# A change to a kernel

A Trainium2 kernel in Tile. Each change is traced through the code before it is run; then its result is given, and at the end why.

## The inputs

From the reference program:

~~~python
D_MODEL = 1024
BATCH = 1
SEQ = 512
DEPTH = 1
HEAD_DIM = 64
BLOCK = 128
EPS = 1e-6
NEG_INF = -1e30
SWA_Q_HEADS = 8
SWA_KV_HEADS = 2
SWA_WINDOW = 128
DIL_PATTERNS = ((128, 1), (512, 4), (2048, 16))
N_DIL = 3
DIL_HEADS = 4
SSM_GROUP = 16
SSM_GROUPS = 32
SSM_WIDTH = SSM_GROUP * SSM_GROUPS
SSM_STATE = 64
DT_MIN = 1e-3
DT_MAX = 1e-1
N_BRANCH = 3
FFN_DIM = 2816
CONV_WIDTH = 3
A_Q = SWA_Q_HEADS * HEAD_DIM
A_KV = SWA_KV_HEADS * HEAD_DIM
B_Q = N_DIL * DIL_HEADS * HEAD_DIM
B_KV = DIL_HEADS * HEAD_DIM
GATE_W = N_BRANCH * D_MODEL
IN_SPLITS = (A_Q, A_KV, A_KV, B_Q, B_KV, B_KV, SSM_WIDTH, GATE_W)
IN_WIDTH = A_Q + 2 * A_KV + B_Q + 2 * B_KV + SSM_WIDTH + GATE_W
kernel_name = "hybrid_swa_dilated_s5_gated_block"
~~~

The reference program's inputs, by name, type and shape:

~~~text
x: float32 [1, 512, 1024]
norm_mix: float32 [1, 1024]
w_in: float32 [1, 1024, 5632]
attn_sinks: float32 [1, 8]
ssm_lambda_re: float32 [1, 32, 64]
ssm_lambda_im: float32 [1, 32, 64]
ssm_log_dt: float32 [1, 32]
ssm_b_re: float32 [1, 32, 64, 16]
ssm_b_im: float32 [1, 32, 64, 16]
ssm_c_re: float32 [1, 32, 16, 64]
ssm_c_im: float32 [1, 32, 16, 64]
ssm_d: float32 [1, 512]
w_glu: float32 [1, 512, 512]
b_glu: float32 [1, 512]
w_branch_a: float32 [1, 512, 1024]
w_branch_b: float32 [1, 256, 1024]
w_branch_c: float32 [1, 512, 1024]
w_out: float32 [1, 1024, 1024]
norm_ffn: float32 [1, 1024]
w_up: float32 [1, 1024, 5632]
conv_w: float32 [1, 3, 5632]
conv_b: float32 [1, 5632]
w_down: float32 [1, 2816, 1024]
norm_final: float32 [1024]
~~~

## The kernel

This version passes the check below. Parts that the changes do not touch are left out, as marked.

~~~python
import math
from contextlib import ExitStack
import concourse.bass as bass
import concourse.tile as tile
from concourse import mybir
from concourse._compat import with_exitstack
from concourse.masks import make_identity
F32 = mybir.dt.float32
F32R = mybir.dt.float32r
I32 = mybir.dt.int32
AF = mybir.ActivationFunctionType
ALU = mybir.AluOpType
AX = mybir.AxisListType
NWARM = 32
AUX_FIRST = (7, 11, 15, 19, 33, 35)
T = 512
DM = 1024
KD = DM // 128
NT = T // 128
FF = 2816
NF = FF // 128
EPS = 1e-6
NEG = -1e30
SCALE = 0.125
C_QA, C_KA, C_VA, C_QD, C_KD, C_VD, C_U, C_G = 0, 512, 640, 768, 1536, 1792, 2048, 2560
@with_exitstack
def hybrid_block(
    ctx: ExitStack,
    tc: tile.TileContext,
    x, norm_mix, w_in, attn_sinks, lam_re, lam_im, log_dt, b_re, b_im, c_re, c_im, d_skip,
    w_glu, b_glu, w_branch_a, w_branch_b, w_branch_c, w_out, norm_ffn, w_up, conv_w, conv_b,
    w_down, norm_final, out,
):
    nc = tc.nc
    V, S, G, PE, SY = nc.vector, nc.scalar, nc.gpsimd, nc.tensor, nc.sync
    ctx.enter_context(tc.manual_schedule())
    const = ctx.enter_context(tc.tile_pool(name="const", bufs=1))
    st = ctx.enter_context(tc.tile_pool(name="st", bufs=4))
    hp_ = ctx.enter_context(tc.tile_pool(name="hT", bufs=1))
    yp = ctx.enter_context(tc.tile_pool(name="y8k", bufs=3))
    sl = ctx.enter_context(tc.tile_pool(name="sl", bufs=46))
    dr = ctx.enter_context(tc.tile_pool(name="dr", bufs=2, space=bass.MemoryType.DRAM))
    psp = ctx.enter_context(tc.tile_pool(name="psp", bufs=2, space=bass.MemoryType.PSUM))
    PSB = {"mm": 2, "sc": 2, "pt": 2, "o": 2}
    def slot(shape, dt=F32, name="s"):
        return sl.tile(shape, dt, tag="s", name=name)
    def y8(shape, dt=F32, name="y"):
        return yp.tile(shape, dt, tag="y8", name=name)
    def bank(tag, shape=(128, 512), name=None):
        return psp.tile(list(shape), F32, tag=tag, bufs=PSB[tag], name=name or tag)
    def cst(shape, name, dt=F32):
        return const.tile(shape, dt, name=name)
    def copy_act(o, i, scale=None):
        if scale is None:
            S.activation(o, i, AF.Copy)
        else:
            S.activation(o, i, AF.Copy, scale=scale)
    class Chunk:
        def __init__(self, loads, pieces):
            self.loads, self.defs, self.p = loads, pieces, {}
            self.own = pieces[0][2] is not None
        def load(self):
            self.raw = st.tile([128, 2048], F32, tag="raw", bufs=2, name="raw")
            for dst, src in self.loads:
                SY.dma_start(dst(self.raw), src)
        def split(self, i, hi_eng=None, lo_eng=None):
            shape, pairs, mk = self.defs[i]
            hi, lo = (mk or piece)(shape, "whi"), (mk or piece)(shape, "wlo")
            for view, src in pairs:
                r = src(self.raw)
                if hi_eng is None:
                    copy_act(view(hi), r)
                else:
                    hi_eng.tensor_copy(view(hi), r)
                (lo_eng or V).tensor_tensor(view(lo), r, view(hi).bitcast(F32), op=ALU.subtract)
            self.p[i] = (hi, lo)
    def piece(shape, tag):
        return st.tile(shape, F32R, tag=tag, name=tag)
    def full(t):
        return t
    def cols(w, c0, nl=1):
# ... lines 82 to 89 left out
        c.get = lambda k, a: tuple(t[:, k % 4, a * 128:a * 128 + 128] for t in c.p[k // 4])
        return c
    def qcols(w, cc):
        def v(r):
            return r[:, :].rearrange("p (k g n) -> p k g n", g=2, n=128)
        def src(r, i, j):
            return v(r)[:, 4 * i:4 * i + 4].rearrange("p k g (j d) -> p k j g d", j=2)[:, :, j, :, :]
        loads = []
        for g in range(2):
            c0 = C_QA + g * 256 + cc * 128
            loads.append((lambda r, g=g: v(r)[:, :, g, :],
                          w.rearrange("(k p) n -> p k n", p=128)[:, :, c0:c0 + 128]))
        c = Chunk(loads, [([128, 4, 2, 2, 64],
                           [(lambda t, j=j: t[:, :, j, :, :], lambda r, i=i, j=j: src(r, i, j)) for j in range(2)],
                           None) for i in range(2)])
        c.get = lambda k, a: tuple(t[:, k % 4, a, :, :].rearrange("p g d -> p (g d)") for t in c.p[k // 4])
        return c
    def rows(nk, n, loads):
        pc = 1024 // nk
        def v(r):
            return r[:, :].rearrange("p (k n) -> p k n", n=n)
        c = Chunk([(lambda r, d=d: d(v(r)), s) for d, s in loads],
                  [([128, nk, pc], [(lambda t: t[:, :, :], lambda r, i=i: v(r)[:, :, i * pc:(i + 1) * pc])], None)
                   for i in range(n // pc)])
        def get(k, a):
            o = a * 128 % pc
            return tuple(t[:, k, o:o + 128] for t in c.p[a * 128 // pc])
        c.get = get
        return c
    def krows(w, k0, nk, c0, mk=None):
        def v(r):
            return r[:, 0:nk * 512].rearrange("p (k n) -> p k n", n=512)
        c = Chunk([(v, w.rearrange("(k p) n -> p k n", p=128)[:, k0:k0 + nk, c0:c0 + 512])],
                  [([128, 2, 512], [(lambda t: t[:, :, :], lambda r, i=i: v(r)[:, 2 * i:2 * i + 2, :])], None)
                   for i in range(nk // 2)] if mk is None else
                  [([128, 1, 512], [(lambda t: t[:, :, :], lambda r, i=i: v(r)[:, i:i + 1, :])], mk)
                   for i in range(nk)])
# ... lines 127 to 132 stand in the diff
        PE.matmul(ps, wh, xl, start=False, stop=False)
        PE.matmul(ps, wl, xh, start=False, stop=last)
    def mm3m(ps, xh, xl, w, first, last):
        wh, wl = w
        PE.matmul(ps, xh, wh, start=first, stop=False)
        PE.matmul(ps, xh, wl, start=False, stop=False)
        PE.matmul(ps, xl, wh, start=False, stop=last)
    def tile_mm(ps, w, c, nk, act, o=slice(0, T)):
        for k in range(nk):
            xh, xl = act(k)
            mm3(ps[:, o], w.get(k, c), xh[:, o], xl[:, o], k == 0, k == nk - 1)
    units = []
    early = {}
    later = []
    plan = {}
    def add(chunk, fn):
        units.append((chunk, fn))
        return len(units) - 1
    def before(u, *fns):
        plan.setdefault(u, []).extend(fns)
    def run(first, live):
        order, start, last = [], [], {}
        for u, (c, _) in enumerate(units):
            if id(c) not in last:
                order.append(c)
                start.append(u)
            last[id(c)] = u
        state = {"loaded": 1, "live": live}
        done = [0] * len(order)
# ... lines 162 to 167 stand in the diff
            if ci >= len(order):
                return
            c = order[ci]
            while done[ci] < min(n, len(c.defs)):
                if not c.own:
                    if state["live"] == 4:
                        return
                    state["live"] += 1
# ... lines 176 to 182 stand in the diff
            ci = order.index(c)
            cur = max(cur, ci)
            split_to(ci, 99)
            assert done[ci] == len(c.defs)
            fs = plan.get(u, []) + later
            later.clear()
            if u in AUX_FIRST:
                for f in fs:
                    f()
                fs = []
            if cur + 1 < len(order):
                left = len(order[cur + 1].defs) - done[cur + 1]
                split_to(cur + 1, done[cur + 1] - (-left // (start[cur + 1] - u)))
            for c2, n in early.get(u, []):
                split_to(order.index(c2), n)
            for f in fs:
                f()
            fn()
            if last[id(c)] == u and not c.own:
                state["live"] -= len(c.defs)
    queue = []
    deferring = [False]
    def emit(fn):
        if deferring[0]:
            queue.append(fn)
        else:
            fn()
    def pump(n):
        for _ in range(min(n, len(queue))):
            queue.pop(0)()
    def ts(o, i, s1, op0, s2=None, op1=None):
        if op1 is None:
            emit(lambda: V.tensor_scalar(o, i, s1, None, op0=op0))
        else:
            emit(lambda: V.tensor_scalar(o, i, s1, s2, op0=op0, op1=op1))
        return o
    def stt(o, a, s, b, op0, op1):
        emit(lambda: V.scalar_tensor_tensor(o, a, s, b, op0=op0, op1=op1))
        return o
    def tt(o, a, b, op, eng=None):
        emit(lambda: (eng or V).tensor_tensor(o, a, b, op=op))
        return o
    mhalf, epsv = cst([128, 1], "mhalf"), cst([128, 1], "epsv")
    V.memset(mhalf, -0.5)
    V.memset(epsv, EPS)
    warm = cst([128, 1], "warm")
    S.activation(warm, mhalf, AF.Tanh)
    ident = cst([128, 128], "ident")
    make_identity(nc, ident)
    xa = [y8([128, 2, DM], name=f"x{i}") for i in range(2)]
    def load_x(t):
        SY.dma_start(xa[t // 2][:, t % 2, :], x[0, t * 128:(t + 1) * 128, :])
# ... lines 235 to 255 left out
    for tl, src in zip(braw, (b_re, b_im)):
        SY.dma_start(tl, src.rearrange("o (q g) p h -> (o g p) q h", g=2))
    craw = [slot([128, 4, 2, 64], name="craw") for _ in range(2)]
    for tl, src in zip(craw, (c_re, c_im)):
# ... lines 260 to 263 left out
    hT = [hp_.tile([128, KD, T], F32R, tag=n, name=n) for n in ("hTh", "hTl")]
# ... lines 265 to 267 left out
        G.tensor_tensor(dst, dst, mhalf.to_broadcast(list(dst.shape)), op=ALU.pow)
    def to_hT(pair, xs, gcol, dst, tags, hook=lambda: None):
        for kk in range(KD // 2):
# ... lines 271 to 285 left out
    def square1(t):
        junk = st.tile([128, DM], F32, tag="whi", name="junk")
# ... lines 288 to 290 left out
    def scale1(t):
        xv, rs = xa[t // 2][:, t % 2, :], stat[:, 4 + t:5 + t]
# ... lines 293 to 309 left out
        for kind, ks in ((0, range(KD)), (2, range(kh)), (1, range(KD)), (2, range(kh, KD))):
# ... lines 311 to 347 left out
    MUL, ADD, SUB = ALU.mult, ALU.add, ALU.subtract
# ... lines 349 to 454 left out
        for _ in range(6):
# ... lines 456 to 472 left out
        W.append(y8([128, 2, 4, 16, 16], name="W"))
        wt.extend(slot([128, 2, 16, 16], name="wt") for _ in range(2))
        cmul([W[0][:, i, 3] for i in range(2)], [b[:, :, :] for b in braw], [bc(fr), bc(fi)],
             [t[:, i] for t in wt for i in range(2)])
        for tau in (2, 1, 0):
# ... lines 478 to 490 left out
        DI.append(slot([128, 16, 32], name="DI"))
# ... lines 492 to 496 left out
    def ssm_cpow():
        Vw.append(y8([128, 2, 4, 16, 16], name="Vw"))
        vt = [slot([128, 2, 16, 16], name="vt") for _ in range(2)]
        prev = V0
        for k in range(4):
            nxt = [Vw[0][:, i, k] for i in range(2)]
# ... lines 503 to 507 left out
    def expand(dst, src, j, scale=None):
# ... lines 509 to 511 left out
    def ssm_bd(j):
        for i in range(2):
            expand(BDs[j % 2][i], W[0][:, i], j)
        US[j] = slot([128, 4, 128], name="us")
        for tau in range(4):
            V.tensor_copy(US[j][32 * tau:32 * tau + 32],
                          uT[0][32 * j:32 * j + 32].rearrange("p t (c a) -> p t c a", a=4)[:, :, :, tau])
    def ssm_inj(j):
        bd = BDs[j % 2]
        INJ[j] = [slot([128, 4, 128], name="inj") for _ in range(2)]
        for i in range(2):
            pb = bank("pt")
            for t in range(4):
                PE.transpose(pb[:, t * 128:(t + 1) * 128],
                             bd[i][:, t].rearrange("p k g h -> p (k g h)"), ident)
            copy_act(INJ[j][i][:, :, :], pb[:, :].rearrange("p (t c) -> p t c", t=4))
        pk = bank("o", (128, 4, 32))
        for t in range(4):
            for i in range(2):
                PE.matmul(pk[:, t, :], bd[i][:, t].rearrange("p k g h -> p (k g h)"),
                          V0b[i][:, 4 * t + j].rearrange("p g h -> p (g h)"), start=(i == 0), stop=(i == 1))
        tz = TZ[j]
        for ti in range(4):
            for to in range(ti + 1, 4):
                b = 3 - (to - ti)
                copy_act(tz[32 * ti:32 * ti + 32, :, to, :], pk[32 * b:32 * b + 32, :, :])
        for ti in range(4):
            tt(tz[32 * ti:32 * ti + 32, :, ti, :], pk[96:128, :, :],
               DI[0][96:128].rearrange("p (t j) c -> p t j c", j=4)[:, :, j, :], ADD)
    def ssm_ob(j):
        for i in range(2):
            expand(OB[j][i], Vw[0][:, i], j, None if i == 0 else -1.0)
    yS = []
    Es, Xs, A4s = {}, {}, {}
    def ssm_e(j):
        def v(tab):
            return tab.rearrange("p (t j) b -> p t j b", j=4)[:, :, j, :]
        b = [v(t)[:, :, None, :].to_broadcast([128, 4, 8, 16]) for t in eb]
        a = [v(t)[:, :, :, None].to_broadcast([128, 4, 8, 16]) for t in ea]
        E = [slot([128, 4, 8, 16], name="E") for _ in range(2)]
        t0 = slot([128, 4, 8, 16], name="et")
        tt(E[0], b[0], a[0], MUL, G)
        tt(t0, b[1], a[1], MUL, G)
        tt(E[0], E[0], t0, SUB, G)
        tt(E[1], b[0], a[1], MUL, G)
        tt(t0, b[1], a[0], MUL, G)
        tt(E[1], E[1], t0, ADD, G)
        Es[j] = [e[:, :, :, :].rearrange("p t a b -> p (t a b)") for e in E]
        A4s[j] = slot([128, 4, 128], name="a4")
        V.tensor_copy(A4s[j], mag4.rearrange("p (t j) -> p t j", j=4)[:, :, j:j + 1].to_broadcast([128, 4, 128]))
        V.memset(A4s[j][:, :, 0:1], 0.0)
    def ssm_m1(j):
        Er, Ei = Es.pop(j)
        s = []
        inj = INJ.pop(j)
        for i in range(2):
            pb = bank("sc", (128, 4, 128))
            for t in range(4):
                PE.matmul(pb[:, t, :], inj[i][:, t, :], US[j][:, t, :], start=True, stop=True)
            s.append(pb[:, :, :].rearrange("p t c -> p (t c)"))
        a, b, zr, zi = (slot([128, 512], name="z")[:, :] for _ in range(4))
        tt(zr, s[0], Er, MUL)
        tt(a, s[1], Ei, MUL)
        tt(zi, s[1], Er, MUL)
        tt(b, s[0], Ei, MUL)
        tt(zr, zr, a, ADD, G)
        tt(zi, zi, b, SUB, G)
        a4 = A4s.pop(j)[:, :, :].rearrange("p t c -> p (t c)")
        V.tensor_tensor_scan(a, a4, zr, 0.0, op0=MUL, op1=ADD)
        V.tensor_tensor_scan(b, a4, zi, 0.0, op0=MUL, op1=ADD)
        yield
        X = [slot([128, 4, 128], name="X") for _ in range(2)]
        x3 = slot([128, 512], name="xt")[:, :]
        def sh(v):
            return v.rearrange("p (t c) -> p t c", c=128)[:, :, 0:127]
        for i in range(2):
            G.memset(X[i][:, :, 0:1], 0.0)
        tt(zr, a, Er, MUL)
        tt(x3, b, Ei, MUL)
        tt(X[0][:, :, 1:128], sh(zr), sh(x3), SUB, G)
        tt(zi, a, Ei, MUL)
        tt(b, b, Er, MUL)
        tt(X[1][:, :, 1:128], sh(zi), sh(b), ADD, G)
        Xs[j] = X
        yield
    def ssm_m2(j):
        if not yS:
            yS.append(y8([128, 4, T], name="yS"))
        X, tz, us, ob = Xs.pop(j), TZ.pop(j), US.pop(j), OB.pop(j)
        py = bank("o", (128, 4, 128))
        for t in range(4):
            PE.matmul(py[:, t, :], tz[:, t].rearrange("p a b -> p (a b)"), us[:, t, :], start=True, stop=False)
            for i in range(2):
                PE.matmul(py[:, t, :], ob[i][:, t].rearrange("p k g h -> p (k g h)"), X[i][:, t, :],
                          start=False, stop=(i == 1))
        for tau in range(4):
            o = yS[0][32 * j:32 * j + 32].rearrange("p t (c a) -> p t c a", a=4)[:, :, :, tau]
            copy_act(o, py[32 * tau:32 * tau + 32])
    def to_nat(src, name, strided=False):
        pb = bank("pt")
        v = src[:, :].rearrange("p (i r) -> p r i", r=4) if strided else src[:, :].rearrange("p (b i) -> p b i", b=4)
        for b in range(4):
            PE.transpose(pb[:, b * 128:(b + 1) * 128], v[:, b, :], ident)
        o = slot([128, 4, 128], name=name)
        copy_act(o, pb[:, :].rearrange("p (b c) -> p b c", b=4))
        return o
    proj = {}
    def proj_unit(chunk, a, key):
        def fn():
            ps = bank("mm")
            tile_mm(ps, chunk, a, KD, h_act)
            proj[key] = slot([128, T], name="pj")
            copy_act(proj[key], ps)
        return add(chunk, fn)
    ya = []
    VA = []
    def attn_a(i):
        nk = 1 if i == 0 else 2
        k0 = 0 if i == 0 else (i - 1) * 128
        mx, nm, l, es = (cst([128, 8], f"{n}{i}") for n in ("mxA", "nmA", "lA", "esA"))
        kA = proj["kA"]
        P = {}
        for jp in range(2):
            pb = [bank("sc", (128, 2, 256)) for _ in range(2)]
            for a in range(2):
                for g in range(2):
                    p = slice(64 * g, 64 * g + 64)
                    PE.matmul(pb[g][:, a, 0:nk * 128], proj["qA", 2 * jp + a][p, i * 128:i * 128 + 128],
                              kA[p, k0:k0 + nk * 128], start=True, stop=True)
            for g in range(2):
                sm = slot([128, 2, 256], name="smA")
                for a in range(2):
                    h = g * 4 + 2 * jp + a
                    P[h] = sm[:, a, 0:nk * 128]
                    V.tensor_tensor_reduce(out=P[h], in0=pb[g][:, a, 0:nk * 128],
                                           in1=maskA[:, 256 - nk * 128:256], scale=1.0, scalar=-3e38,
                                           op0=ADD, op1=ALU.max, accum_out=mx[:, h:h + 1])
            if jp == 0:
                yield
        stt(nm, mx, -SCALE, nsink, MUL, ALU.min)
        tt(es, sink, nm, ADD)
        S.activation(es, es, AF.Exp)
        for h in range(8):
            S.activation(P[h], P[h], AF.Exp, bias=nm[:, h:h + 1], scale=SCALE, accum_out=l[:, h:h + 1])
        tt(l, l, es, ADD)
        V.reciprocal(l, l)
        for h in range(8):
            ts(P[h], P[h], l[:, h:h + 1], MUL)
        yield
        if not ya:
            ya.extend(y8([128, 4, T], F32R, name=f"ya{n}") for n in range(2))
        po = bank("o")
        for kb in range(nk):
# ... lines 665 to 686 left out
        S.activation(a, y, AF.Square, scale=math.sqrt(0.044715))
        stt(a, a, 1.0, y, ADD, MUL)
        yield
        S.activation(a, a, AF.Tanh, scale=GC)
# ... lines 691 to 696 left out
    def glu_unit(chunk, t):
        def fn():
            if not yc:
                yc.extend(y8([128, 4, T], F32R, name=f"yc{i}") for i in range(2))
            ps = bank("mm")
# ... lines 702 to 709 left out
    VB = {}
    def r4(v):
        return v.rearrange("p (i r) -> p r i", r=4)
    def attn_b(hp):
# ... lines 714 to 716 left out
        for ip in range(2):
            pb = [bank("sc", (128, 2, 256)) for _ in range(2)]
            for a in range(2):
                i = 2 * ip + a
                nk, k0 = (1, 0) if i == 0 else (2, (i - 1) * 128)
# ... lines 722 to 725 left out
            for e in range(2):
                sm = slot([128, 2, 256], name="smB0")
                for a in range(2):
                    i = 2 * ip + a
                    nk = 1 if i == 0 else 2
# ... lines 731 to 754 left out
        for g in (1, 2):
# ... lines 756 to 769 left out
            for e in range(2):
                for r in range(4):
                    v = P12[g, e][:, r, :]
                    S.activation(v, v, AF.Exp, bias=nm[:, g, r, e:e + 1], scale=SCALE,
                                 accum_out=l[:, g, r, e:e + 1])
# ... lines 775 to 823 left out
        for kb in range(2):
            pTs = []
            first = 1 if kb == 0 else 0
# ... lines 827 to 846 left out
    def gate_unit(chunk, a, b, d):
        def fn():
            ps = bank("mm")
# ... lines 850 to 860 left out
    def branch_unit(chunk, a, nk, act, b, d):
        def fn():
            ps = bank("mm" if b == 0 or d % 4 < 2 else "o", name="mm")
# ... lines 864 to 878 left out
        copy_act(mh[d], m[d], scale=0.5)
        stt(ml[d], m[d], 0.5, mh[d][:, :].bitcast(F32), MUL, SUB)
    def branch_units(nk, loads, act, b):
        n = 2048 // nk
        us_ = []
        for c in range(DM // n):
            ch = rows(nk, n, loads(c * n, n))
# ... lines 886 to 888 left out
    x1 = []
    acc = {}
    ssq, fss = cst([128, 16], "ssq"), cst([128, 16], "fss")
# ... lines 892 to 895 left out
    def residual(t, half, ps, sq):
        o = slice(half * 512, half * 512 + 512)
        v = x1[t // 2][:, t % 2, o]
        tt(v, v, ps, ADD)
        S.activation(ps, v, AF.Square, accum_out=sq[:, half * 4 + t:half * 4 + t + 1])
# ... lines 901 to 905 left out
    def out_unit(chunk, pair, half, ci, last):
        def fn():
            if not x1:
                x1.extend(y8([128, 2, DM], name=f"x1{i}") for i in range(2))
                for t in range(NT):
                    SY.dma_start(x1[t // 2][:, t % 2, :], x[0, t * 128:(t + 1) * 128, :])
            toks = (2 * pair, 2 * pair + 1)
            first = ci == (0 if half == 0 else 0)
            order = [(t, k) for k in range(4) for t in toks]
            if first:
                for t in toks:
                    acc[t] = bank(("sc", "o") [half] if pair == 0 else ("sc", "mm")[half], name="acc")
            if ci == 1:
                order = [(t, k) for t in toks for k in range(4)]
            for t, k in order:
                kk = ci * 4 + k
                o = slice(t * 128, t * 128 + 128)
                mm3m(acc[t], mh[kk][:, o], ml[kk][:, o], chunk.get(k), kk == 0, kk == KD - 1)
                if kk == KD - 1:
                    residual(t, half, acc[t], ssq)
                    if last:
                        r = rms(t, ssq)
                        xs[t] = [slot([128, 512], name="xs") for _ in range(2)]
                        for hf in range(2):
                            ts(xs[t][hf], x1[t // 2][:, t % 2, hf * 512:hf * 512 + 512], r, MUL)
        return fn
    def norm2(pair, tags):
        if not h2:
            h2.extend(hp_.tile([128, KD, T], F32R, tag=n, name=n + "2") for n in ("hTh", "hTl"))
        to_hT(pair, [lambda k, x_=xs[2 * pair + i]: x_[k // 4][:, k % 4 * 128:k % 4 * 128 + 128] for i in range(2)],
              vcol2[:, 0:8], h2, tags)
    cpar = cst([128, 4, NF * 2], "cpar")
    cws = []
    def conv_load():
        for i in range(2):
            cws.append(slot([88, 128], name="cw"))
            for a in range(2):
                k = 2 * i + a
                src = conv_w[0, k] if k < 3 else conv_b[0]
                SY.dma_start(cws[i][44 * a:44 * a + 44, :], src.rearrange("(k p) -> k p", p=128))
    def conv_params():
        for i in range(2):
            pb = bank("pt")
            PE.transpose(pb[:, 0:88], cws[i], ident[0:88, 0:88])
            V.tensor_copy(cpar[:, 2 * i:2 * i + 2, :].rearrange("p a k -> p (a k)"), pb[:, 0:88])
    def conv(dst, ps, f):
# ... lines 952 to 958 stand in the diff
        if not cc:
            cc.append(y8([128, 4, T], name="cc"))
        f = 2 * c + a
        g, v = cc[0][:, a, :], cc[0][:, 2 + a, :]
        if not val:
            conv(g, ps, f)
            later.append(lambda: S.activation(g, g, AF.Silu))
            return
# ... lines 967 to 976 stand in the diff
                fps[c, a, val] = bank(tag, name="up")
            tile_mm(fps[c, a, val], chunk, a, KD, h2_act, o)
# ... lines 979 to 1059 stand in the diff
        for t in OB[j]:
            V.memset(t, 0.0)
        S.activation(TZ[j][:, :, :, :].rearrange("p a b c -> p (a b c)"), epsv.to_broadcast([128, 512]), AF.Copy,
                     scale=0.0)
    wup = bank("o", name="wup")
    for i in range(NWARM):
        PE.transpose(wup[:, 0:128], ident, ident)
    masks_pool()
    for i in range(2):
        V0b.append(slot([128, 16, 2, 16], name="V0b"))
        G.memset(V0b[i], 0.0)
    for j in range(2):
        BDs.append([slot([128, 4, 4, 2, 16], name="bd") for _ in range(2)])
        for i in range(2):
            G.memset(BDs[j][i], 0.0)
    pv = bank("o")
# ... lines 1076 to 1083 left out
    cu[0].split(0, V, G)
    cu[0].split(1, V, G)
# ... lines 1086 to 1094 left out
    cu[1].split(0, V, G)
    cu[1].split(1, V, G)
# ... lines 1097 to 1104 left out
    add(cu[1], lambda: u_second(1))
    for c in range(2):
        ch = qcols(w_in[0], c)
        for a in range(2):
            proj_unit(ch, a, ("qA", 2 * c + a))
    ch = cols(w_in[0], C_KA)
    proj_unit(ch, 0, "kA")
    proj_unit(ch, 1, "vA")
    for c, ch in enumerate(gate_chunks(0)):
        for a in range(2):
            gate_unit(ch, a, 0, 2 * c + a)
    for c0, key in ((C_KD, lambda a: ("kB", a)), (C_QD, lambda a: ("qB", 0, a)), (C_VD, lambda a: ("vB", a)),
                    (C_QD + 256, lambda a: ("qB", 1, a)), (C_QD + 512, lambda a: ("qB", 2, a))):
        ch = cols(w_in[0], c0)
        for a in range(2):
            proj_unit(ch, a, key(a))
# ... lines 1121 to 1124 left out
    for c, ch in enumerate(gate_chunks(1)):
        for a in range(2):
            gate_unit(ch, a, 1, 2 * c + a)
    gc = gate_chunks(2)
    for c, ch in enumerate(gc[:2]):
        for a in range(2):
            gate_unit(ch, a, 2, 2 * c + a)
    ch = rows(4, 512, [(lambda r: r, w_glu[0].rearrange("(k p) n -> p k n", p=128))])
    for t in range(4):
        glu_unit(ch, t)
    wb = w_branch_b[0].rearrange("(k p) n -> p k n", p=128)
    branch_units(2, lambda c0, n: [(lambda r: r, wb[:, :, c0:c0 + n])], lambda k: (yb[k][0], yb[k][1]), 1)
    for c, ch in enumerate(gc[2:]):
        for a in range(2):
            gate_unit(ch, a, 2, 4 + 2 * c + a)
# ... lines 1140 to 1143 left out
    mk = lambda shape, tag: slot(shape, F32R, name="wo")
    ko = [krows(w_out[0], 4 * (i % 2), 4, 512 * (i // 2), mk if i < 2 else None) for i in range(4)]
    for pair, half, last in ((0, 0, False), (0, 1, True), (1, 1, False), (1, 0, True)):
        for ci in range(2):
            add(ko[2 * half + ci], out_unit(ko[2 * half + ci], pair, half, ci, last))
    for u, i, n in ((63, 0, 1), (64, 0, 2), (65, 0, 3), (66, 0, 4), (66, 1, 1), (67, 1, 2), (68, 1, 3), (69, 1, 4),
                    (69, 2, 1), (70, 2, 2), (71, 3, 1), (72, 3, 2)):
        early.setdefault(u, []).append((ko[i], n))
    u_up = len(units)
    for c in range(NF // 2):
        cg, cv = cols(w_up[0], c * 256), cols(w_up[0], FF + c * 256)
        for o in ((P0_, P1_) if c == 0 else (slice(0, T),)):
            for val, ch in enumerate((cg, cv)):
# ... lines 1157 to 1168 stand in the diff
    A = [attn_a(i) for i in range(4)]
    B = [attn_b(i) for i in range(2)]
    M = [ssm_m1(j) for j in range(4)]
    before(0, lambda: pump(99), ssm_b, lambda: pump(6), ssm_phase)
    before(1, lambda: pump(9))
    before(2, lambda: pump(9))
    before(3, lambda: ssm_bd(0))
    before(4, lambda: ssm_inj(0), lambda: ssm_bd(1), lambda: ssm_e(0), st_(CP))
    before(5, lambda: ssm_inj(1), lambda: ssm_bd(2))
    before(6, lambda: ssm_inj(2), lambda: ssm_bd(3), st_(CP), st_(A[0]))
    before(7, st_(A[0]), lambda: ssm_inj(3))
    before(8, lambda: VA.append(to_nat(proj["vA"], "VA")), lambda: ssm_ob(0), lambda: ssm_ob(1))
    before(9, st_(A[0]), st_(M[0]), lambda: ssm_ob(2))
    before(10, lambda: ssm_ob(3), st_(A[0]), st_(M[0]), st_(A[1]))
    before(11, st_(A[1]))
    before(12, lambda: ssm_m2(0), lambda: ssm_e(1))
    before(13, st_(A[1]), st_(M[1]))
    before(14, st_(A[1]), st_(M[1]), st_(A[2]))
    before(15, st_(A[1]), st_(A[2]))
    before(16, lambda: ssm_m2(1), lambda: ssm_e(2))
    before(17, st_(A[2]), st_(M[2]))
    before(18, st_(A[2]), st_(M[2]), st_(A[3]))
    before(19, st_(A[2]), st_(A[3]))
    before(20, lambda: ssm_m2(2), lambda: VB.setdefault(0, [to_nat(proj["vB", 0], "VB0")]), lambda: ssm_e(3))
    before(21, st_(A[3]), st_(M[3]), lambda: VB[0].append(to_nat(proj["vB", 0], "VB1", True)))
    before(22, st_(A[3]), st_(M[3]), lambda: VB.setdefault(1, [to_nat(proj["vB", 1], "VB0")]))
    before(23, st_(A[3]), lambda: VB[1].append(to_nat(proj["vB", 1], "VB1", True)))
    before(24, lambda: ssm_m2(3))
    for u, h in ((25, 0), (26, 0), (28, 0), (30, 0), (31, 1), (32, 1), (33, 0), (34, 1), (35, 0), (36, 0), (36, 1),
                 (37, 0), (38, 0), (39, 1), (41, 1), (42, 1), (43, 1), (44, 1)):
        before(u, st_(B[h]))
    for t in range(4):
        g = gelu(t)
        for i in range(3):
            before(37 + t + i, st_(g))
    before(27, conv_load)
    before(30, conv_params)
# ... lines 1206 to 1212 stand in the diff
        'w_out', 'norm_ffn', 'w_up', 'conv_w', 'conv_b', 'w_down', 'norm_final']
_OUTS = [((1, 512, 1024), 'float32')]
def kernel(**inputs):
    import numpy as _np
    import concourse.bacc as _bacc
    import concourse.tile as _tile
    from concourse import mybir as _mybir
    from concourse.bass_utils import run_bass_kernel_spmd as _run
    nc = _bacc.Bacc("TRN2", target_bir_lowering=False, num_devices=1)
    arrays, args = {}, []
    for name in _INS:
        a = _np.ascontiguousarray(inputs[name])
        arrays[f"in_{name}_dram"] = a
        args.append(nc.dram_tensor(f"in_{name}_dram", a.shape, _mybir.dt.from_np(a.dtype), kind="ExternalInput").ap())
    for i, (shape, dtype) in enumerate(_OUTS):
        dt = _mybir.dt.from_np(_np.dtype(dtype))
        args.append(nc.dram_tensor(f"out_{i}_dram", shape, dt, kind="ExternalOutput").ap())
# ... lines 1230 to 1233 left out
~~~

## The check

Each version is built for the chip and then run in the instruction-level simulator with its race detector on. The run must end, and the outputs must be finite and agree with the reference within bounds. A version can fail by a data race, a semaphore race, a deadlock, NaN or inf, wrong values, a read of memory that it has not written, or a refusal by the build. The simulator fills memory that was never written with NaN and refuses most reads of bytes that still belong to an earlier tile. Tile gives a tile its slot at its first write; tiles of one tag take their slots in the order in which the code first writes them, while other ready work may be reordered; a deadlock over slots is found when the kernel is built.

## Change 1, to the kernel above

~~~diff
--- before.py
+++ after.py
@@ -127,6 +127,26 @@
         n = 2 if mk is None else 1
         c.get = lambda k: tuple(t[:, k % n, :] for t in c.p[k // n])
         return c
+    class Sum:
+        def __init__(self, k0, nk, col, row):
+            self.k0, self.nk, self.col, self.row = k0, nk, col, row
+            self.src = w_down[0].rearrange("(k h p) n -> p k h n", h=2, p=128)
+            self.defs, self.p, self.own, self.plus = [1], {}, False, None
+        def block(self, col, row):
+            return self.src[:, self.k0:self.k0 + self.nk, row, col * 512:col * 512 + 512]
+        def load(self):
+            self.raw = raw_tile(self.nk)
+            SY.dma_start(self.raw, self.block(self.col, self.row))
+        def split(self, i, hi_eng=None, lo_eng=None):
+            r = self.raw
+            if self.plus is not None:
+                V.tensor_tensor(r, r, self.plus.raw, op=ADD)
+            hi, lo = (piece([128, 2, 512], n)[:, 0:self.nk, :] for n in ("whi", "wlo"))
+            copy_act(hi, r)
+            V.tensor_tensor(lo, r, hi.bitcast(F32), op=SUB)
+            self.p[0] = (hi, lo)
+        def get(self, k):
+            return tuple(t[:, k, :] for t in self.p[0])
     def mm3(ps, w, xh, xl, first, last):
         wh, wl = w
         PE.matmul(ps, wh, xh, start=first, stop=False)
@@ -162,6 +182,8 @@
         done[0] = len(first.defs)
         def load_to(n):
             while state["loaded"] < min(n, len(order)):
+                if isinstance(order[state["loaded"]], Sum) and rn[0] >= 4 and not RB:
+                    return
                 order[state["loaded"]].load()
                 state["loaded"] += 1
         def split_to(ci, n):
@@ -176,7 +198,7 @@
                 c.split(done[ci], None, G if c.own and done[ci] % 2 else V)
                 done[ci] += 1
             if done[ci] == len(c.defs):
-                load_to(ci + 3)
+                load_to(ci + (6 if isinstance(c, Sum) else 3))
         load_to(3)
         cur = -1
         for u, (c, fn) in enumerate(units):
@@ -952,7 +974,7 @@
         S.activation(dst, ps, AF.Identity, bias=cpar[:, 3, f:f + 1], scale=cpar[:, 2, f:f + 1])
         stt(dst[:, 1:T], ps[:, 0:T - 1], cpar[:, 1, f:f + 1], dst[:, 1:T], MUL, ADD)
         stt(dst[:, 2:T], ps[:, 0:T - 2], cpar[:, 0, f:f + 1], dst[:, 2:T], MUL, ADD)
-    gh, gl, cc = {}, {}, []
+    cc = []
     fps = {}
     def up_use(c, a, val):
         ps = fps.pop((c, a, val))
@@ -967,10 +989,55 @@
         conv(v, ps, NF + f)
         def product():
             tt(v, v, g, MUL)
-            gh[f], gl[f] = slot([128, T], F32R, name="gh"), slot([128, T], F32R, name="gl")
-            copy_act(gh[f], v)
-            later.append(lambda: tt(gl[f], v, gh[f][:, :].bitcast(F32), SUB))
+            if a:
+                later.append(lambda: sums(c))
         later.append(product)
+    NP, FULL = NF // 2, 5
+    H, R = {}, {}
+    Q0, Q1 = slice(0, 256), slice(256, 512)
+    other = {}
+    def store(dt=F32R):
+        if other.get(dt):
+            return other[dt].pop(0)
+        return slot([128, T], dt, name="op")[:, :]
+    def parts(key, src, view=lambda t: t):
+        h, l = store(), store()
+        copy_act(view(h), src)
+        tt(view(l), src, view(h).bitcast(F32), SUB)
+        H[key] = (h, l)
+    def sums(c):
+        if c == NP - 2:
+            for dt in (F32, F32R):
+                y = y8([128, 4, T], dt, name="ops")
+                other[dt] = [y[:, j, :] for j in range(4)]
+        if c % 2 == 0:
+            R[c, 4] = slot([128, T], name="op")[:, :] if c < NP - 1 else RS[0]
+        v = cc[0][:, 2:4, :]
+        a11, a12, a21, a22 = (v[:, j, t * 256:t * 256 + 256] for t in range(2) for j in range(2))
+        s5 = s6 = a21
+        tt(R[c - c % 2, 4][:, Q1 if c % 2 else Q0], a11, a21, SUB)
+        tt(s5, a21, a22, SUB)
+        parts((c, 1), v[:, 0, :])
+        tt(s6, s5, a11, SUB)
+        two = lambda t: t.rearrange("p (j n) -> p j n", j=2)
+        if c < FULL:
+            parts((c, 2), v[:, :, Q1], two)
+        else:
+            R[c, 2] = store(F32)
+            copy_act(two(R[c, 2]), v[:, :, Q1])
+        R[c, 3] = store(F32)
+        copy_act(R[c, 3][:, Q0], a12)
+        tt(R[c, 3][:, Q1], a12, s6, ADD)
+    def late(c, i):
+        parts((c, i), R.pop((c, i)))
+    TOK = {"p1": (1, 0), "p5": (1, 1), "p6": (2, 0), "p4": (2, 1), "p2": (3, 0), "p3": (3, 1)}
+    def tok(c, kind):
+        if kind == "p7":
+            key, j = (c - c % 2, 4), c % 2
+        else:
+            i, j = TOK[kind]
+            key = (c, i)
+        return tuple(t[:, j * 256:j * 256 + 256] for t in H[key])
     def up_unit(chunk, c, a, val, o, tag):
         def fn():
             if o.start == 0:
@@ -979,81 +1046,88 @@
             if o.stop == T:
                 up_use(c, a, val)
         return fn
-    gfin = []
-    def load_gfin():
-        gfin.append(hp_.tile([128, DM], F32, tag="hTh", name="gfin"))
+    gfin, x2, RS, RB, RW, rn = [], [], [], [], [], [0]
+    xd = dr.tile([T, DM], F32, tag="xd", bufs=1, name="xd")
+    def park():
+        for t in range(NT):
+            SY.dma_start(xd[t * 128:(t + 1) * 128, :], x1[t // 2][:, t % 2, :])
+    def down_begin():
+        x2.append(hp_.tile([128, NT, DM], F32, tag="hTh", name="x2"))
+        big = hp_.tile([128, 4, DM], F32, tag="hTl", name="big")
+        gfin.append(big[:, 0, :])
+        RS.append(big[:, 1, 0:512])
+        RB.extend(big[:, j, :] for j in (2, 3))
+    def down_loads():
+        SY.dma_start(x2[0], xd[:, :].rearrange("(t p) n -> p t n", p=128))
         SY.dma_start(gfin[0], norm_final[None, :].to_broadcast([128, DM]))
-    DTAG = (("sc", "sc", "pt", "pt"), ("mm", "mm", "o", "o"))
-    def down_unit(chunk, half, k0, n):
+    def raw_tile(nk):
+        j = rn[0] % 6
+        rn[0] += 1
+        if j < 4 and len(RW) <= j // 2:
+            RW.append(st.tile([128, 2048], F32, tag="raw", bufs=2, name="raw"))
+        t = RW[j // 2][:, j % 2 * 1024:j % 2 * 1024 + 1024] if j < 4 else RB[j - 4]
+        return t.rearrange("p (k n) -> p k n", n=512)[:, 0:nk, :]
+    PS = {}
+    BANK = {"p1": "sc", "p5": "pt", "p6": "mm", "p4": "o", "p2": "sc", "p7": "mm", "p3": "o"}
+    def xv(t, half):
+        return x2[0][:, t, half * 512:half * 512 + 512]
+    def add_to(t, half, ps, op=ADD):
+        tt(xv(t, half), xv(t, half), ps, op)
+    def square(t, half, junk):
+        S.activation(junk, xv(t, half), AF.Square, accum_out=fss[:, 2 * t + half:2 * t + half + 1])
+    def down_unit(chunk, kind, k0, n, first, last):
         def fn():
-            if k0 == 0:
-                for t in range(NT):
-                    acc[t] = bank(DTAG[half][t], name="acc")
-            order = [(t, k) for k in range(n) for t in range(NT)]
-            whole = slice(0, 512)
-            if k0 + n == NF:
-                order = [(t, k) for t in range(NT) for k in range(n)]
-                if half == 1:
-                    order = order[:-n]
-            order = [(t, k, whole) for t, k in order]
-            final = k0 + n == NF and half == 1
-            if final:
-                order += [(NT - 1, k, c) for c in (slice(0, 256), slice(256, 512)) for k in range(n)]
-                fin = {0: bank("sc", name="fin"), 256: bank("pt", name="fin")}
-            for t, k, c in order:
-                o = slice(t * 128, t * 128 + 128)
-                kk = k0 + k
-                w = tuple(v[:, c] for v in chunk.get(k))
-                if final and t == NT - 1:
-                    ps, starts, stops = fin[c.start][:, 0:256], k == 0, k == n - 1
-                else:
-                    ps = acc[t]
-                    starts, stops = kk == 0, kk == (NF - 5 if half == 1 and t == NT - 1 else NF - 1)
-                mm3m(ps, gh[kk][:, o], gl[kk][:, o], w, starts, stops)
-                if not stops:
-                    continue
-                if kk < NF - 1:
-                    y = x1[t // 2][:, t % 2, 512:1024]
-                    tt(y, y, ps, ADD)
-                    continue
-                if half == 0:
-                    residual(t, half, acc[t], fss)
-                    row = x1[t // 2][:, t % 2, whole]
-                    stt(fss[:, 8 + t:9 + t], fss[:, t:t + 1], 1.0 / DM, epsv, MUL, ADD)
-                    tt(row, row, gfin[0][:, whole], MUL, G)
-                    continue
-                y, oc = x1[t // 2][:, t % 2, 512 + c.start:512 + c.stop], cc[0][:, t, c]
-                ss = fss[:, 4 + t:5 + t] if c.start == 0 else fss[:, 12:13]
-                tt(y, y, ps, ADD)
-                S.activation(ps, y, AF.Square, accum_out=ss)
-                for f in rest[:1] if final and t == NT - 1 else rest[:]:
-                    rest.remove(f)
-                    f()
-                tt(oc, y, gfin[0][:, 512 + c.start:512 + c.stop], MUL, G if t < NT - 2 else V)
-                parts.append(ss)
-                if c.stop == 512:
-                    for ss in parts:
-                        ms = fss[:, 8 + t:9 + t]
-                        stt(ms, ss, 1.0 / DM, ms, MUL, ADD)
-                    parts.clear()
-                    finish(t)
+            for t in range(2):
+                if first:
+                    PS[kind, t] = bank(BANK[kind], name=kind)
+                for k in range(n):
+                    xh, xl = (v[:, t * 128:t * 128 + 128] for v in tok(k0 + k, kind))
+                    mm3m(PS[kind, t], xh, xl, chunk.get(k), first and k == 0,
+                         last and k == n - 1)
+                if last:
+                    ends(kind, t)
         return fn
-    parts, rest = [], []
+    def ends(kind, t):
+        ps = PS[kind, t]
+        if kind == "p1":
+            es[t] = slot([128, 512], name="e")
+            copy_act(es[t], ps)
+            add_to(t, 0, ps)
+        elif kind == "p6":
+            tt(es[t], es[t], ps, ADD)
+        elif kind == "p4":
+            e, p5 = es[t], PS["p5", t]
+            add_to(2 + t, 0, e)
+            add_to(2 + t, 0, ps)
+            tt(e, p5, e, SUB)
+            later.append(lambda: (add_to(t, 1, e), add_to(2 + t, 1, e)))
+        elif kind == "p2":
+            add_to(t, 0, ps)
+            square(t, 0, ps)
+            part(t, 0)
+        elif kind == "p7":
+            add_to(2 + t, 0, ps)
+            square(2 + t, 0, ps)
+            add_to(2 + t, 1, ps, SUB)
+            square(2 + t, 1, ps)
+            part(2 + t, 0)
+            finish(2 + t)
+        elif kind == "p3":
+            add_to(t, 1, ps)
+            square(t, 1, ps)
+            finish(t)
+    es = {}
+    def part(t, half):
+        ms, ss = fss[:, 8 + t:9 + t], fss[:, 2 * t + half:2 * t + half + 1]
+        stt(ms, ss, 1.0 / DM, epsv if half == 0 else ms, MUL, ADD)
     def finish(t):
-        ms, row, y = fss[:, 8 + t:9 + t], x1[t // 2][:, t % 2, 0:512], cc[0][:, t, :]
+        ms = fss[:, 8 + t:9 + t]
+        part(t, 1)
         G.tensor_tensor(ms, ms, mhalf, op=ALU.pow)
-        def first():
-            copy_act(row, row, scale=ms)
-            SY.dma_start(out[0, t * 128:(t + 1) * 128, 0:512], row)
-        def second():
-            ts(y, y, ms, MUL)
-            SY.dma_start(out[0, t * 128:(t + 1) * 128, 512:1024], y)
-        rest.extend((first, second))
-        if t == NT - 1:
-            first()
-            second()
-        elif t < NT - 2:
-            rest.pop(0)()
+        for half in range(2):
+            o = slice(half * 512, half * 512 + 512)
+            stt(xv(t, half), xv(t, half), ms, gfin[0][:, o], MUL, MUL)
+            SY.dma_start(out[0, t * 128:(t + 1) * 128, o], xv(t, half))
     for j in range(4):
         OB[j] = [slot([128, 4, 4, 2, 16], name="ob") for _ in range(2)]
         TZ[j] = slot([128, 4, 4, 32], name="tz")
@@ -1157,12 +1231,32 @@
                 for a in range(2):
                     add(ch, up_unit(ch, c, a, val, o, ("mm", "o")[val]))
     u_down = len(units)
-    for half in range(2):
-        k0 = 0
-        for n in (2, 4, 4, 4, 4, 4):
-            ch = krows(w_down[0], k0, n, half * 512)
-            add(ch, down_unit(ch, half, k0, n))
-            k0 += n
+    SWEEPS = ((("p1", 0, 0, None), ("p5", 1, 0, "p1"), ("p6", 1, 1, "p5"), ("p4", 0, 1, "p6")),
+              (("p2", 0, 1, None), ("p7", 1, 0, "p3"), ("p3", 1, 1, None)))
+    GROUPS = [(c, min(2, NP - c)) for c in range(0, NP, 2)]
+    sums_ = []
+    for i, sweep in enumerate(SWEEPS):
+        gs = GROUPS if i == 0 else GROUPS[-1:] + GROUPS[:-1]
+        for j, (k0, n) in enumerate(gs):
+            group = {kind: Sum(k0, n, col, row) for kind, col, row, _ in sweep}
+            for kind, col, row, plus in sweep:
+                ch = group[kind]
+                ch.plus = group.get(plus)
+                u = add(ch, down_unit(ch, kind, k0, n, j == 0, j == len(gs) - 1))
+                sums_.append((u, ch))
+                if kind == sweep[1][0]:
+                    nxt = gs[j + 1] if j + 1 < len(gs) else (NP - 1, 1) if i == 0 else None
+                    if nxt and (i == 1 or j + 1 == len(gs)):
+                        fs = [(c, 3) for c in range(nxt[0], nxt[0] + nxt[1])] + [(nxt[0], 4)]
+                    else:
+                        fs = [(c, 2) for c in range(nxt[0], nxt[0] + nxt[1]) if c >= FULL] if nxt else []
+                    for d, (c, o) in enumerate(fs):
+                        before(u + min(d, len(sweep) - 2), lambda c=c, o=o: late(c, o))
+    for i, (u, ch) in enumerate(sums_):
+        for d in (2, 3):
+            if i + d < len(sums_):
+                early.setdefault(u, []).append((sums_[i + d][1], 1))
+    early.setdefault(u_down - 1, []).append((sums_[1][1], 1))
     def st_(g):
         return lambda: next(g)
     CP = ssm_cpow()
@@ -1206,7 +1300,9 @@
     before(u_out + 2, lambda: S.activation(warm, mhalf, AF.Silu))
     before(u_out + 5, lambda: norm2(0, ("pt", "o", "pt", "o")))
     before(u_up + 2, lambda: norm2(1, ("pt", "sc", "pt", "sc")))
-    before(u_down + 1, load_gfin)
+    before(u_up + 3, park)
+    before(u_down, down_begin)
+    before(u_down + 2, down_loads)
     run(cu[1], 2)
 _INS = ['x', 'norm_mix', 'w_in', 'attn_sinks', 'ssm_lambda_re', 'ssm_lambda_im', 'ssm_log_dt', 'ssm_b_re',
         'ssm_b_im', 'ssm_c_re', 'ssm_c_im', 'ssm_d', 'w_glu', 'b_glu', 'w_branch_a', 'w_branch_b', 'w_branch_c',
~~~

### Trace

1. The hunks in order:
- `Sum`: new weight chunk. It adds another chunk's raw block in place, then makes `whi`/`wlo` pieces ([128,2,512], tags of 4 buffers).
- `load_to`/`split_to`: the raw load stops at `rn[0] >= 4 and not RB`; a Sum looks 6 ahead.
- `up_use`: `gh`/`gl` removed; after the second product, `sums(c)` is deferred.
- `parts`, `sums`, `late`, `tok`: operands of a seven-product scheme in tag `s` (46 slots), two `y8` tiles, and `RS`.
- `park`, `down_begin`, `down_loads`: x1 goes to DRAM `xd` and returns as `x2` in tag `hTh`; `big` in `hTl` holds gfin, RS and two RB rows.
- `down_unit`, `ends`, `part`, `finish`: banks `sc`, `pt`, `mm`, `o`, and the new epilogue.
- Unit list: two sweeps over 6 groups, with `late` and early-split plans. Final `before` lines follow.

2. Algebra. `v` gives a11=(t0,j0), a12=(t0,j1), a21=(t1,j0), a22=(t1,j1). The activation sides are p1 a11, p5 s5=a21-a22, p6 s6=s5-a11, p4 a22, p2 a12, p3 a12+s6, p7 a11-a21. Weight sides are p1 B11, p5 B11+B12, p6 B11+B12+B22, p4 all four, p2 B21, p7 B12+B22, p3 B22. With U=p1+p6: C11=p1+p2, C21=U+p7+p4, C12=p5-U+p3, C22=p5-U-p7. Expanding C21: (a21-a22)B11 - a22(B12+B22) + a22(sum of B) = a21B11 + a22B21, correct. C22 gives a21B12 + a22B22, correct. The formulas hold.

3. In-place a21. `s5 = s6 = a21`: R4 reads a21 first, s5 overwrites it, `parts((c, 1), ...)` reads (a11, s5), then s6 overwrites it and `v[:, :, Q1]` yields (s6, a22). Tile orders the write after the reads. Right.

4. Raw buffers. Is every raw block loaded before its split? With L the last up chunk, the split of L-1 loads Sum0 into RW[0], whose slot L-1 has left. Unit u_down-2 splits Sum0 and loads Sums 1 to 3; RW[1] takes L's slot after L's split. Sum4 meets `rn[0] >= 4 and not RB`. At u_down, Sums 2 and 3 are split, then `down_begin` fills RB. At u_down+1, `split_to(ci, 99)` reaches `load_to(ci + 6)` even though nothing remains to split, so Sums 4, 5 and 6 load before Sum4's early split. After the split of k, the load reaches k+5 and overwrites k-1, whose last use was k's `plus`. In sweep 1, p7 uses p3, which is k+1 and already loaded.

5. Pieces. At u_down-1 cv10 holds 2, Sum0 1 and Sum1 1, so 4. At u_down: 2, then Sums 2 and 3 make 4, minus one at the end. At a middle unit, k to k+3 are live, again 4. Four buffers suffice.

6. Tag `s`. c=0..4: H1 takes 2, H2 2, R3 1, so 25. c=5..8: H1 2, R2 1, R3 1, so 16. R4 for c=0,2,4,6,8 takes 5. The sum is 46, the pool size. c=9 and 10 need 4 F32R (H1) and 4 F32 (R2, R3), exactly the two `ops` tiles. The y8 slots come from x1, whose last new read is `park` at u_up+3. Group 0 frees 8 slots before `late(5, 2)` in group 1 takes 2. Space closes.

7. Banks. p1 `sc`, p5 `pt`, p6 `mm`, p4 `o`, two each. p5 stays until `tt(e, p5, e, SUB)` at p4, and nothing else takes `pt` before then. Each group has its own bank, so no start flag clears another's bits. Each vector op has one PSUM input, which is what the Trainium skill's PSUM page permits.

8. RS. NF=22, so NP=11 and c=10 is a group of one. `sums(10)` takes `RS[0]`, that is `big[:, 1, 0:512]`. `sums(10)` is deferred to u_down+1, after `down_begin`, so the name exists. Who writes these 512 columns? `tt(R[c - c % 2, 4][:, Q1 if c % 2 else Q0], a11, a21, SUB)` with c=10 writes Q0, columns 0..255. There is no c=11 to write Q1. Other writes to `big` are gfin in row 0 and the raw blocks in rows 2 and 3.

9. Who reads them? In sweep 0's last group, `nxt` is (10,1), so fs = [(10,3),(10,4)]. `late(10, 4)` calls `parts((10, 4), RS[0])`, and `copy_act(view(h), src)` reads all 512 columns, followed by the `tt` on all 512. For c=0,2,..,8 the odd partner fills Q1; for 10 nothing does. Columns 256..511 still hold what the previous `hTl` tile, the low part of h2, left there. `tok(10, "p7")` uses only j=0, so the results from those columns are unused, but the read itself is executed. Nothing printed closes this.

10. The other operands: R[c,3] gets Q0 and Q1, and R[c,2] all 512 columns. `es[t]` is written at p1. `fss` columns 8+t are written by `part(t, 0)` before `part(t, 1)` in each order: for t=0,1, p2 precedes p3. `x2` is loaded at u_down+2, while p1 first adds to it at the last group. Those are covered.

11. Epilogue of p7. `add_to(2 + t, 0, ps)`, then `square(2 + t, 0, ps)`. `square` is `S.activation(junk, xv(t, half), AF.Square, ...)` with junk = ps, so it overwrites the p7 bank with squares. Next `add_to(2 + t, 1, ps, SUB)` subtracts those squares, not p7. Tile preserves this program order, so C22, tokens 256..511 and columns 512..1023, is wrong though finite. This is a second certain fault, later in the program: sweep 1's last group against the end of sweep 0. For p2 and p3 the square comes after ps's last use, so they are sound.

12. Weighing. Both faults occur on every schedule. The copy of the half-written RS comes first, and the check refuses most reads of bytes still holding an earlier tile's data. If it let that read through, the unused half would do no harm and the p7 epilogue would then give wrong values. Forecast: a refused read at `late(10, 4)`, with wrong values as the alternative.

Verdict before the run: it reads memory that it has not written, or goes out of bounds (chance of passing: 3 in 100).

### Result

The version read memory that it had not written, or went out of bounds.

~~~text
RuntimeError: Attempt to read data for sbuf tensor big_5989 (id: 699) accessed memory that's potentially conflicting with
  - hTl2_4073 (line 956, id: 528)
~~~

## Trying a fix

Steps 8 and 9 of the trace found this fault. `big_5989` is the `hTl` tile whose row 1 holds `RS[0]`. Its 512-column read by `late(10, 4)` meets the bytes of `hTl2_4073` in the unwritten half. The read must stop at column 256. Step 11's overwritten `p7` bank needs mending as well.

~~~diff
--- before.py
+++ after.py
@@ -1030,5 +1030,6 @@
         tt(R[c, 3][:, Q1], a12, s6, ADD)
     def late(c, i):
-        parts((c, i), R.pop((c, i)))
+        n = slice(0, 256 if (c, i) == (NP - 1, 4) else 512)
+        parts((c, i), R.pop((c, i))[:, n], lambda t: t[:, n])
     TOK = {"p1": (1, 0), "p5": (1, 1), "p6": (2, 0), "p4": (2, 1), "p2": (3, 0), "p3": (3, 1)}
     def tok(c, kind):
@@ -1108,6 +1109,6 @@
         elif kind == "p7":
             add_to(2 + t, 0, ps)
+            add_to(2 + t, 1, ps, SUB)
             square(2 + t, 0, ps)
-            add_to(2 + t, 1, ps, SUB)
             square(2 + t, 1, ps)
             part(2 + t, 0)
~~~

`late(10, 4)` now reads and writes only columns 0 to 255, and `tok(10, "p7")` takes only those with j=0, so the unwritten half is never touched. The `p7` bank is added and subtracted before either square replaces it. No tile, slot or bank is added, so the space totals stay. The remaining risk is a fault in code that the refused read kept from running, such as the raw rotation in sweep 1 or the final adds; recounting found none. Chance of passing: 87 in 100.

The patched version passed the check.

The run confirms that the two hunks together pass the check; it tests neither alone, so no run shows what the old order of the `p7` squares gives, and the patched version was not run on a chip. The narrowed read cures the refused access and gives up only the conversion of an unused half. Another place to mend was `sums(10)`, which could write `Q1` of `RS[0]`, at the cost of an extra write.

## Why change 1 failed

The deciding rule is the check's: most reads of bytes that still belong to an earlier tile are refused, this copy's among them, whether or not a consumer uses the result. Before the change, `gh[f]` and `gl[f]` were each written over all T columns, and nothing was packed in pairs. By the code, a chip would compute unused values from the stale half, while the p7 epilogue would give it wrong sums.

The trace in hindsight. The forecast was right, and steps 8 and 9 decided it by counting the writers of `RS[0]` against its readers. Step 4 has one false count: "Unit u_down-2 splits Sum0 and loads Sums 1 to 3". Completing the last up chunk's split already calls `load_to(ci + 3)`, which reaches Sum1; Sum0's split then adds Sums 2 and 3 before the `rn[0] >= 4` stop. Its conclusion stands. Step 11's second fault is real by the code, but no run showed it alone. The patched version does not have it, because both `add_to` calls now precede the squares. The 46 slots of step 6 and the four pieces of step 5 recount correctly from the printed code, and the patch changes neither.

To carry over. When operands are packed in pairs and the number of blocks is odd, check that whoever converts the last pair reads only the half that was written, or that something writes the other half first. When a PSUM bank serves as junk output, check that every reader of the value it held comes first.
